# A change to a kernel

A Trainium2 kernel in raw Bass. Each change is traced through the code before it is run; then its result is given, and at the end why.

## The inputs

From the reference program:

~~~python
D_MODEL = 1024
BATCH = 1
SEQ = 256
DEPTH = 2
DEC_BATCH = 8
DEC_SEQ = 4
PAST_LEN = 1024
PAGE_SIZE = 128
HEAD_DIM = 64
MIX_W = D_MODEL
N_HEADS = MIX_W // HEAD_DIM
GLA_HEADS = N_HEADS // 4
GM_HEADS = N_HEADS // 4
SB_HEADS = N_HEADS - GLA_HEADS - GM_HEADS
GLA_W = GLA_HEADS * HEAD_DIM
GM_W = GM_HEADS * HEAD_DIM
SB_W = SB_HEADS * HEAD_DIM
GLA_LOWRANK = 16
GLA_TAU = 16.0
GLA_CHUNK = 64
GM_CHUNK = 128
SB_BLOCK = 128
SB_BIAS_INIT = -6.0
D_FF = ((8 * D_MODEL // 3 + 127) // 128) * 128
N_COND = 9
MACARON_W = 0.5
EPS = 1e-6
IN_COLS = 4 * GLA_W + GLA_LOWRANK + 2 * GM_W + 3 * SB_W
kernel_name = "hymba_gla_gmlp_stickbreak_macaron_decode"
_drawn_inputs = setup_inputs
def setup_inputs(seed: int = 0) -> dict:
    key = jax.random.key(seed)
    ks = jax.random.split(key, 26)
    f32 = jnp.float32
    nrm = lambda k, shape, s: jax.random.normal(k, shape, f32) * s
    n_pages = PAST_LEN // PAGE_SIZE
    n_used = DEC_BATCH * n_pages
    n_pool = n_used + max(1, n_used // 4)
    perm = jax.random.permutation(ks[0], n_pool)
    page_table = perm[:n_used].reshape(DEC_BATCH, n_pages).astype(jnp.int32)
    return {
        "x_prompt": nrm(ks[1], (BATCH, SEQ, D_MODEL), 1.0),
        "x_sample": nrm(ks[2], (DEC_BATCH, DEC_SEQ, D_MODEL), 1.0),
        "c_prompt": nrm(ks[3], (BATCH, D_MODEL), 1.0),
        "c_sample": nrm(ks[4], (DEC_BATCH, D_MODEL), 1.0),
        "cache_sb_k": nrm(ks[5], (DEPTH, n_pool, PAGE_SIZE, SB_HEADS, HEAD_DIM), 1.0),
        "cache_sb_v": nrm(ks[6], (DEPTH, n_pool, PAGE_SIZE, SB_HEADS, HEAD_DIM), 1.0),
        "state_gla": nrm(ks[7], (DEPTH, DEC_BATCH, GLA_HEADS, HEAD_DIM, HEAD_DIM), 1.0),
        "page_table": page_table,
        "cond_w": nrm(ks[8], (DEPTH, D_MODEL, N_COND * D_MODEL), 0.5 * D_MODEL ** -0.5),
        "cond_b": nrm(ks[9], (DEPTH, N_COND * D_MODEL), 0.02),
        "norm_pre": 1.0 + nrm(ks[10], (DEPTH, 3, D_MODEL), 0.05),
        "norm_post": 1.0 + nrm(ks[11], (DEPTH, 3, D_MODEL), 0.05),
        "ffn_w_in": nrm(ks[12], (DEPTH, 2, D_MODEL, 2 * D_FF), D_MODEL ** -0.5),
        "ffn_w_out": nrm(ks[13], (DEPTH, 2, D_FF, D_MODEL), D_FF ** -0.5),
        "mix_w_in": nrm(ks[14], (DEPTH, D_MODEL, IN_COLS), D_MODEL ** -0.5),
        "mix_w_out": nrm(ks[15], (DEPTH, MIX_W, D_MODEL), MIX_W ** -0.5),
        "gla_w_gate2": nrm(ks[16], (DEPTH, GLA_LOWRANK, GLA_W), GLA_LOWRANK ** -0.5),
        "gla_b_gate": nrm(ks[17], (DEPTH, GLA_W), 0.1),
        "gla_norm": 1.0 + nrm(ks[18], (DEPTH, GLA_W), 0.05),
        "gm_ln_w": 1.0 + nrm(ks[19], (DEPTH, GM_W), 0.05),
        "gm_ln_b": nrm(ks[20], (DEPTH, GM_W), 0.02),
        "gm_ws": nrm(ks[21], (DEPTH, GM_HEADS, GM_CHUNK, GM_CHUNK), GM_CHUNK ** -0.5),
        "gm_bs": 1.0 + nrm(ks[22], (DEPTH, GM_HEADS, GM_CHUNK), 0.1),
        "sb_bias": SB_BIAS_INIT + nrm(ks[23], (DEPTH, SB_HEADS), 0.5),
    }
def setup_inputs(seed=0):
    import zlib
    import numpy as np
    out = dict(_drawn_inputs(seed))
    spreads = {}
    factors = {'gla_norm': 17.945,
     'gm_ln_b': 2.938,
     'sb_bias': 38.304,
     'cache_sb_k': 8.0,
     'cache_sb_v': 8.0,
     'gm_bs': 4.346}
    for name, (base, spread) in spreads.items():
        noise = np.random.default_rng([zlib.crc32(name.encode()), seed]).standard_normal(out[name].shape)
        drawn = base * np.exp(spread * noise) if base else spread * noise
        out[name] = __import__('jax').numpy.asarray(drawn.astype(out[name].dtype))
    for name, factor in factors.items():
        out[name] = (out[name] * factor).astype(out[name].dtype)
    return out
~~~

## The kernel

This version passes the check below. Parts that the changes do not touch are left out, as marked.

~~~python
from contextlib import ExitStack
import numpy as np
import concourse.bass as bass
from concourse import mybir
F32 = mybir.dt.float32
F32R = mybir.dt.float32r
I32 = mybir.dt.int32
ALU = mybir.AluOpType
ACT = mybir.ActivationFunctionType
ds = bass.ds
P = 128
# ... lines 12 to 18 stand in the diff
    def at(self, layer, k):
        return layer * self.per_layer + (self.start + k)
def decoder_step(nc, x_prompt, x_sample, c_prompt, c_sample, cache_sb_k, cache_sb_v, state_gla,
# ... lines 22 to 25 left out
    L, NPOOL, PAGE, SBH, HD = cache_sb_k.shape
    D = x_prompt.shape[2]
    NP = x_prompt.shape[1]
    B, TS = x_sample.shape[:2]
# ... lines 30 to 35 stand in the diff
    NPG = page_table.shape[1]
    GH = state_gla.shape[2]
    GW = GH * HD
# ... lines 39 to 43 left out
    PT_ = NP // P
    PR = SBH // 2
    GP = GH // 2
# ... lines 47 to 53 stand in the diff
    N_IN, N_OUT, N_MI, N_MO = FB, 2 * KB, NF // 2, KB // 2
    POS_IN = [0, N_IN + N_OUT + N_MI + N_MO]
    POS_OUT = [N_IN, POS_IN[1] + N_IN]
    POS_MI = N_IN + N_OUT
    POS_MO = POS_MI + N_MI
    NW = POS_OUT[1] + N_OUT
    NCH = 3 * D // 256
# ... lines 61 to 65 left out
    YB_OUT = [0, KB + 2 + N_MO + 2]
    YB_MO = KB + 2
    ctx = ExitStack()
    with ctx:
        sems = []
        def signal(name, per_layer=1, start=0):
            s = Signal(ctx.enter_context(nc.semaphore(name)), per_layer, start)
            sems.append(s)
            return s
        BASE = 16512
        TOP = 229344
        at = [BASE]
        def tile(name, shape, dt=F32, offset=None):
            words = int(np.prod(shape[1:]))
            here = at[0] if offset is None else offset
            t = nc.alloc_sbuf_tensor_at(name, shape, dt, offset=here)
            if offset is None:
                at[0] += -(-words * 4 // 32) * 32
            assert here + words * 4 <= TOP, (name, here, words)
            return t
        raw = tile("raw", [P, 2, 2048])
        w_hi = tile("w_hi", [P, 2, 2048], F32R)
        w_lo = tile("w_lo", [P, 2, 2048], F32R)
        direct = tile("direct", [P, 4, 2048])
        X = tile("X", [P, KB, T])
        y_region = at[0]
        Y = tile("Y", [P, KB, T])
        a_region = at[0]
        a_hi = tile("a_hi", [P, KB, T], F32R)
        a_lo = tile("a_lo", [P, KB, T], F32R)
        a_end = at[0]
        M = tile("M", [P, 3, NF, NC])
        cT = tile("cT", [P, KB, 32])
# ... lines 99 to 106 stand in the diff
        suffix = tile("suffix", [P, P])
        causal = tile("causal", [P, P])
# ... lines 109 to 115 left out
        pages = tile("pages", [1, B * NPG], I32)
# ... lines 117 to 123 left out
        eps = tile("eps", [P, 1])
# ... lines 125 to 132 left out
        xsq = tile("xsq", [P, KB, T], F32, shared)
# ... lines 134 to 136 left out
        at[0] = shared
# ... lines 138 to 141 left out
        gt = [tile(f"gt{i}", [P, GP, T]) for i in range(4)]
# ... lines 143 to 154 left out
        at[0] = g0
# ... lines 156 to 162 left out
        at[0] = a_region
# ... lines 164 to 167 left out
        dm = tile("dm", [P, GP, T])
# ... lines 169 to 177 left out
        PS = ctx.enter_context(nc.psum_tensor("PS", [P, 8, 512], F32))
# ... lines 179 to 181 left out
        lo_done = signal("lo_done", 2 * NW, 4)
        w_used = signal("w_used", NW, 2)
# ... lines 184 to 195 left out
        mod_ready = signal("mod_ready", 3, 1)
        gu_free = signal("gu_free", 2 * (N_IN + 2))
        silu_done = signal("silu_done", 2 * N_IN)
        h_ready = signal("h_ready", 2 * N_IN)
# ... lines 200 to 212 stand in the diff
        lrw_ready = signal("lrw_ready")
        pool_past = signal("pool_past", 7)
# ... lines 215 to 232 left out
        gm_std = signal("gm_std")
# ... lines 234 to 258 left out
        o_std = signal("o_std")
# ... lines 260 to 295 left out
        def _(sp):
            def weights(l, pos, j, slot, parts):
                sp.wait_ge(lo_done.sem, lo_done.at(l, 2 * pos - 2) + 2 * j)
                for h, src in enumerate(parts):
# ... lines 300 to 308 stand in the diff
                weights(l, POS_OUT[n], q, slot, [
                    ffn_w_out[l, n, r * P:(r + k) * P, ds(m * P, P)].rearrange("(k p) c -> p k c", p=P)
# ... lines 311 to 314 left out
            def room(l, dp, c):
                sp.wait_ge(direct_used.sem, direct_used.at(l, dp - 3) + c)
            def cond_load(lc, i, c, slot):
                for k in range(4):
                    r0 = (slot % 2) * (D // 2) + k * P
                    src = cond_w[lc, r0:r0 + P, ds(i * 3 * D + c * 1024 + (slot // 2) * 512, 512)]
                    sp.dma_start(direct[:, slot, 512 * k:512 * k + 512], src).then_inc(direct_in[slot].sem, 16)
            def cond(lc, l, i, c, slot):
                room(l, DP_C[i], c * 4 + slot)
                cond_load(lc, i, c, slot)
# ... lines 325 to 345 stand in the diff
                            ffn_out(l, n, i * 2 + s // 2, s % 2, s % 2, i * 4 + s)
                            cond(*conds_out, i, s)
                    with sp.Fori(NCH // 4, N_OUT // 4) as i:
                        for s in range(4):
                            ffn_out(l, n, i * 2 + s // 2, s % 2, s % 2, i * 4 + s)
                else:
                    with sp.Fori(0, N_OUT // 4) as i:
                        for s in range(4):
                            ffn_out(l, n, i * 2 + s // 2, s % 2, s % 2, i * 4 + s)
            sp.dma_start(pages[:, :], page_table.rearrange("b n -> (b n)").unsqueeze(0)).then_inc(rows_in.sem, 16)
            sp.dma_start(ctok[0:1, :], c_prompt).then_inc(rows_in.sem, 16)
            sp.dma_start(ctok[1:NC, :], c_sample).then_inc(rows_in.sem, 16)
            for layer in range(L):
                for r, n, src in ((V_CB, 72, cond_b[layer].rearrange("(r p) -> r p", p=P)),
# ... lines 360 to 364 left out
                                  (V_LB, 2, gm_ln_b[layer].rearrange("(r p) -> r p", p=P))):
                    sp.dma_start(vrow[r:r + n, layer, :], src).then_inc(rows_in.sem, 16)
# ... lines 367 to 372 stand in the diff
                    cond_load(0, 0, i, s)
            sp.wait_ge(rows_in.sem, ROWS * 16)
            with sp.Fori(0, L) as l:
# ... lines 376 to 383 left out
                    mix(l, mix_w_out, POS_MO, s, s, s * 256)
                page_loop(l, cache_sb_k, DP_K)
# ... lines 386 to 392 stand in the diff
            sp.dma_start(y_sample.rearrange("b t d -> (b t) d"), xtok[0:NS, 2, :]).then_inc(y_out.sem, 16)
            sp.wait_ge(y_out.sem, 48)
        @block.tensor
        def _(pe):
            def products(out, slot, word, src_hi, src_lo, k0, n, begins, ends):
                for i in range(n):
                    at_ = word + i * P
                    whi, wlo = w_hi[:, slot, at_:at_ + P], w_lo[:, slot, at_:at_ + P]
                    hi, lo = src_hi[:, k0 + i, :], src_lo[:, k0 + i, :]
                    pe.matmul(out, whi, hi, start=begins and i == 0, stop=False)
                    pe.matmul(out, whi, lo, start=False, stop=False)
                    last = pe.matmul(out, wlo, hi, start=False, stop=ends and i == n - 1)
                return last
            cond_sums = PS[:, 6:8, :].rearrange("p a b -> p (a b)")
            def cond_chunk(l, x, dp, c, slot):
                k = direct_in[slot]
                pair, half = divmod(slot, 2)
# ... lines 410 to 413 left out
                if half == 0:
                    if l is None:
                        pe.wait_ge(cond_copied.sem, c * 2 + pair + 1)
                    else:
                        pe.wait_ge(cond_copied.sem, cond_copied.at(l, 6 * x - 1 + pair) + c * 2)
# ... lines 419 to 425 left out
            def cond_turn():
# ... lines 427 to 432 stand in the diff
                for h in range(2):
                    pe.wait_ge(lo_done.sem, lo_done.at(l, 2 * pos + h + 1) + 2 * j)
                    if h == 0:
                        pe.wait_ge(gu_free.sem, gu_free.at(l, n * (N_IN + 2) + 1) + j)
                    last = products(PS[:, 2 * h + par, 0:T], par, 1024 * h, a_hi, a_lo, 0, KB, True, True)
                last.then_inc(w_used.sem, 1)
            def out_chunk(l, n, q, s):
                pos = POS_OUT[n]
                par, part, bank = s % 2, s % 2, (s // 2) % 2
                for h, (k, cnt) in enumerate(((0, 6), (6, 5))):
                    pe.wait_ge(lo_done.sem, lo_done.at(l, 2 * pos + h + 1) + 2 * q)
                    last = products(PS[:, bank, 0:T], par, 1024 * h, h_hi, h_lo, 11 * part + k, cnt,
                                    part == 0 and h == 0, part == 1 and h == 1)
                last.then_inc(w_used.sem, 1)
            def ffn(l, n, cond_in, cond_out):
# ... lines 448 to 455 stand in the diff
                with pe.Fori(NCH // 2, NCH // 2 + 3) as i:
# ... lines 457 to 463 left out
                yb = YB_OUT[n]
# ... lines 465 to 495 left out
                group(NG - 1, False, turn=bool(cond_out))
# ... lines 497 to 503 stand in the diff
                return (slice(i * P, i * P + P), P) if i < PT_ else (slice(NP, T), NS)
# ... lines 505 to 520 left out
            for g in range(SG):
                last = pe.matmul(PS[:, 2, g * NS:g * NS + NS],
                                 row_query[:, g, :, :, :, :].rearrange("k a b c d -> k (a b c d)"),
# ... lines 524 to 530 stand in the diff
                for s in range(4):
# ... lines 532 to 534 left out
            with pe.Fori(0, L) as l:
                ffn(l, 0, (0, DP_C[1]), (1, DP_C[2]))
                seam_squares(l, 0)
# ... lines 538 to 549 stand in the diff
                    pe.matmul(PS[:, 7, 0:T], lrw_hi[:, k, :], a_hi[:, k, :], start=k == 0, stop=False)
                    pe.matmul(PS[:, 7, 0:T], lrw_hi[:, k, :], a_lo[:, k, :], start=False, stop=False)
                    last = pe.matmul(PS[:, 7, 0:T], lrw_lo[:, k, :], a_hi[:, k, :], start=False, stop=k == KB - 1)
                last.then_inc(lr_sum.sem, 1)
                pe.wait_ge(mix_evac.sem, mix_evac.at(l, N_MI + 2))
# ... lines 555 to 579 left out
                with pe.Fori(0, SG) as i:
# ... lines 581 to 589 left out
                    def score(n):
                        pe.wait_ge(kt_ready.sem, kt_ready.at(l, n + 1) + 4 * NPG * i)
                        smp, page = divmod(n, NPG)
# ... lines 593 to 717 left out
                for g in range(2):
# ... lines 719 to 724 left out
                    for p in range(2):
                        top = snf[:, 512 * p:512 * p + 512]
                        low = snf[:, 1024 + 256 * p:1024 + 256 * p + 256]
                        pe.matmul(PS[:, p, :], suffix[:, :], top, start=True, stop=False)
                        pe.matmul(PS[:, p, :].rearrange("p (h q) -> p h q", h=2)[:, :, P:NP], ones[:, :],
                                  low, start=False, stop=True)
# ... lines 731 to 745 left out
                with pe.Fori(0, SG) as i:
# ... lines 747 to 752 left out
                    for smp in range(4):
                        for q in range(2):
                            slot = (2 * smp + q) % 4
                            k = direct_in[slot]
                            pe.wait_ge(k.sem, k.at(l, DP_V // 4 + 1 + smp // 2) * 64 + 128 * i)
                            for t in range(4):
                                page = 4 * q + t
# ... lines 760 to 803 left out
        def _(act):
            def split(l, pos, i, s, kind="in"):
                for h, (at_, n) in enumerate(halves(kind)):
                    k = raw_in[s][h]
                    act.wait_ge(k.sem, k.at(l, pos // 2 + 1) * 16 + i * 16)
                    if h == 0:
                        act.wait_ge(w_used.sem, w_used.at(l, pos + s - 1) + 2 * i)
                    act.activation(w_hi[:, s, at_:at_ + n], raw[:, s, at_:at_ + n], ACT.Copy)\
                        .then_inc(hi_done.sem, 1)
            def ffn(l, n, after):
                pos, out = POS_IN[n], POS_OUT[n]
                def silu(j, s):
                    act.wait_ge(w_used.sem, w_used.at(l, pos + 1) + j)
                    act.wait_ge(gu_free.sem, gu_free.at(l, n * (N_IN + 2) + 1) + j)
                    act.activation(sg[:, s, :], PS[:, s, 0:T], ACT.Silu).then_inc(silu_done.sem, 1)
                with act.Fori(0, N_IN // 2 - 1) as i:
                    for s in range(2):
                        split(l, pos, i + 1, s)
                        silu(i * 2 + s, s)
                for s in range(2):
                    split(l, out, 0, s, "out")
# ... lines 825 to 830 stand in the diff
                                   PS[:, s:s + 1, 0:T], ACT.Copy)
                    act.activation(ysq[:, s, :], PS[:, s, 0:T], ACT.Square).then_inc(yb_free.sem, 1)
                with act.Fori(0, KB // 2 - 1) as i:
                    for g in range(2):
                        for s in range(2):
                            split(l, out, 2 * i + 1 + g, s, "out")
                        evac(2 * i + g, g)
# ... lines 838 to 864 stand in the diff
            act.activation(cT[:, :, 0:NC], PS[:, 0, 0:KB * NC].rearrange("p (k c) -> p k c", c=NC), ACT.Copy)
# ... lines 866 to 876 stand in the diff
                act.wait_ge(zeroed.sem, zeroed.at(l, 1))
                act.activation(lrw_hi[:, :, 0:LR], lr_raw[:, :, :], ACT.Copy).then_inc(lrw_round.sem, 1)
                act.sem_inc(mix_evac.sem, 2)
                def mix_read(j, s):
                    act.wait_ge(w_used.sem, w_used.at(l, POS_MI + 1) + j)
                    out = Fm[:, 2 * j:2 * j + 2, :] if isinstance(j, int) else Fm[:, ds(2 * j, 2), :]
                    act.activation(out, PS[:, 2 * s:2 * s + 2, 0:T], ACT.Copy).then_inc(mix_evac.sem, 1)
# ... lines 884 to 891 left out
                act.activation(lr[:, :], PS[0:LR, 7, 0:T], ACT.Copy).then_inc(lr_ready.sem, 1)
                for i in range(3):
                    n = P if i < PT_ else NS
# ... lines 895 to 903 stand in the diff
                act.activation(gt[1][:, :, :], gt[1][:, :, :], ACT.Ln, bias=1.0).then_inc(gate_l.sem, 1)
# ... lines 905 to 907 left out
                act.activation(gt[1][:, :, :], gt[2][:, :, :], ACT.Exp, scale=1.0 / TAU).then_inc(gate_e.sem, 1)
# ... lines 909 to 915 left out
                with act.Fori(0, SG) as i:
# ... lines 917 to 920 left out
                    for n in range(4 * NPG):
                        act.wait_ge(kt_t.sem, kt_t.at(l, n + 1) + 4 * NPG * i)
# ... lines 923 to 925 left out
                    act.activation(z[:, ds(i, 1), 0:NOLD], PS[:, 0:2, :].rearrange("p a b -> p (a b)").unsqueeze(1),
                                   ACT.Identity, scale=HD ** -0.5, bias=row_bias[:, :])
                    act.activation(z[:, ds(i, 1), NOLD:], PS[:, 2:3, 0:NS], ACT.Identity,
# ... lines 929 to 937 stand in the diff
                        act.activation(a, a, ACT.Exp)
                    act.drain()
# ... lines 940 to 944 left out
                for p in range(PR):
                    act.wait_ge(zp_sum.sem, zp_sum.at(l, p + 1))
                    for h in range(2):
                        b_ = sbb[:, 2 * p + h:2 * p + h + 1]
                        act.activation(zp0[:, 2 * p + h, :], PS[:, 6, NP * h:NP * h + NP], ACT.Identity,
                                       scale=HD ** -0.5, bias=b_)
                        last = act.activation(zp1[:, 2 * p + h, :], PS[:, 7, P * h:P * h + P], ACT.Identity,
                                              scale=HD ** -0.5, bias=b_)
# ... lines 953 to 963 left out
                with act.Fori(0, SG) as i:
# ... lines 965 to 972 left out
                    for h in range(2):
                        r = slice(64 * h, 64 * h + 64)
                        for smp in range(4):
                            o = PS[r, 5, smp * P:smp * P + P].rearrange("d (p c) -> d p c", p=PR)
                            at_ = 8 * smp + TS * h
                            act.activation(Y[r, 4:8, ds(i * 4 * TS + (NP + TS * smp), TS)], o[:, :, at_:at_ + TS],
                                           ACT.Copy)
                act.drain()
                act.wait_ge(gla_done.sem, gla_done.at(l, 1))
                act.wait_ge(op_evac.sem, op_evac.at(l, PR))
                act.activation(a_hi[:, :, :], Y[:, :, :], ACT.Copy).then_inc(heads_round.sem, 1)
                act.sem_inc(yb_free.sem, 2)
# ... lines 985 to 999 stand in the diff
                n = P if i < PT_ else NS
# ... lines 1001 to 1004 left out
        def _(dve):
            tt, ts_, stt, cp = dve.tensor_tensor, dve.tensor_scalar, dve.scalar_tensor_tensor, dve.tensor_copy
            def split(l, pos, i, s, kind="in"):
                for h, (at_, n) in enumerate(halves(kind)):
                    dve.wait_ge(hi_done.sem, hi_done.at(l, 2 * (pos + s) + h + 1) + 4 * i)
                    tt(w_lo[:, s, at_:at_ + n], raw[:, s, at_:at_ + n], w_hi[:, s, at_:at_ + n],
                       ALU.subtract).then_inc(lo_done.sem, 1)
# ... lines 1012 to 1014 left out
            def modulation(i, v):
# ... lines 1016 to 1020 left out
                dve.drain()
                stt(m[:, KB:2 * KB, :], m[:, KB:2 * KB, :], 1.0, col(V_PRE + KB * i, KB), ALU.add, ALU.mult)
                stt(m[:, 2 * KB:, :], m[:, 2 * KB:, :], 1.0 if i == 1 else 0.5, col(V_POST + KB * i, KB),
                    ALU.mult, ALU.mult).then_inc(mod_ready.sem, 1)
            def sample(t, k0=0, k1=KB):
                return t[:, k0:k1, NP:T].rearrange("p k (b t) -> p k b t", t=TS)
            def per_sample(i, k0):
# ... lines 1028 to 1064 stand in the diff
                def hidden(j, s):
                    dve.wait_ge(silu_done.sem, silu_done.at(l, n * N_IN + 1) + j)
                    at_ = slice(j, j + 1) if isinstance(j, int) else ds(j, 1)
                    tt(hf[:, s:s + 1, :], sg[:, s:s + 1, :], PS[:, 2 + s:3 + s, 0:T], ALU.mult)\
                        .then_inc(gu_free.sem, 1)
                    dve.drain()
                    cp(h_hi[:, at_, :], hf[:, s:s + 1, :])
                    dve.drain()
                    tt(h_lo[:, at_, :], hf[:, s:s + 1, :], h_hi[:, at_, :], ALU.subtract)\
                        .then_inc(h_ready.sem, 1)
                i_in = 1 if n == 0 else 0
                with dve.Fori(0, NCH // 4) as i:
                    for s in range(4):
                        split(l, pos, i * 2 + (s // 2 + 1), s % 2)
                        hidden(i * 4 + s, s % 2)
                        if s >= 2:
                            copy_sums(direct_used.at(l, DP_C[i_in]), i, s - 2)
                with dve.Fori(NCH // 2, N_IN // 2 - 1) as i:
                    for s in range(2):
                        split(l, pos, i + 1, s)
                        hidden(i * 2 + s, s)
                for s in range(2):
                    split(l, out, 0, s, "out")
                    hidden(N_IN - 2 + s, s)
                dve.wait_ge(cond_t.sem, cond_t.at(l, 1 if n == 0 else 3))
                modulation(i_in, (lambda a, k: vec[:, a:a + k]) if n == 0 else (lambda a, k: vecs[:, L - 1, a:a + k]))
                with dve.Fori(0, KB // 2 - 1) as i:
                    for g in range(2):
                        for s in range(2):
                            split(l, out, 2 * i + 1 + g, s, "out")
                        if n == 0:
# ... lines 1096 to 1104 stand in the diff
            dve.sem_inc(lo_done.sem, 4)
# ... lines 1106 to 1111 stand in the diff
                for g in range(2):
                    src = PS[:, 2 + 2 * i + g, :].rearrange("p (k t) -> p k t", k=4)
                    last = cp(X[:, 4 * g:4 * g + 4, P * i:P * i + n], src[:, :, 0:n])
            last.then_inc(start_copied.sem, 1)
            dve.wait_ge(row_set.sem, 1)
            cp(new_mask[:, :, :], PS[:, 2, 0:SG * NS].rearrange("p (g s) -> p g s", g=SG)).then_inc(row_got.sem, 1)
            dve.wait_ge(c_copied.sem, 1)
            with dve.Fori(0, NCH // 4) as i:
                for pair in range(2):
# ... lines 1121 to 1132 stand in the diff
                    .then_inc(lrw_ready.sem, 1)
                with dve.Fori(0, N_MI // 2 - 1) as i:
# ... lines 1135 to 1138 left out
                dve.wait_ge(mix_evac.sem, mix_evac.at(l, N_MI + 2))
# ... lines 1140 to 1157 left out
                dve.drain()
                ts_(gt[2][:, :, :], gt[0][:, :, :], 0.0, None, ALU.min)
                dve.drain()
                stt(gt[1][:, :, :], gt[2][:, :, :], 2.0, gt[0][:, :, :], ALU.mult, ALU.subtract)\
                    .then_inc(gate_n.sem, 1)
# ... lines 1163 to 1171 stand in the diff
                               vec[:, V_LB + j:V_LB + j + 1], ALU.mult, ALU.add)
                last.then_inc(vn_f.sem, 1)
                dve.wait_ge(gate_l.sem, gate_l.at(l, 1))
                tt(gt[0][:, :, :], gt[2][:, :, :], gt[1][:, :, :], ALU.subtract)
                dve.drain()
# ... lines 1177 to 1179 left out
                dve.drain()
# ... lines 1181 to 1271 left out
                for j in range(GP):
# ... lines 1273 to 1277 left out
                    dve.drain()
# ... lines 1279 to 1283 left out
                    last.then_inc(s0_new.sem, 1)
                    if j == 0:
# ... lines 1286 to 1293 stand in the diff
                    last = stt(Y[:, j, :], gt[0][:, j, :], vec[:, V_GN + j:V_GN + j + 1], Fm[:, GG + j, :],
                               ALU.mult, ALU.mult)
                last.then_inc(gla_done.sem, 1)
                dve.drain()
                dve.wait_ge(z_free.sem, z_free.at(l, SG + 1))
                tt(z[:, :, NOLD:], z[:, :, NOLD:], new_mask[:, :, :], ALU.add)
                dve.drain()
                ts_(sm[:, :, :], z[:, :, :], TOP_Z, None, ALU.min).then_inc(sp_n.sem, 1)
# ... lines 1302 to 1322 left out
                for g in range(2):
# ... lines 1324 to 1331 left out
                    tt(z1.rearrange("p h q -> p (h q)"), z1.rearrange("p h q -> p (h q)"),
                       PS[:, 2, :], ALU.subtract).then_inc(c_sub.sem, 1)
# ... lines 1334 to 1339 left out
                dve.drain()
                dve.wait_ge(heads_round.sem, heads_round.at(l, 1))
# ... lines 1342 to 1354 stand in the diff
                pool.drain()
                return pool.affine_select(out=t, in_=src, compare_op=op, fill=fill, base=base,
# ... lines 1357 to 1398 left out
            def after(sig, l, k):
# ... lines 1400 to 1457 left out
    depth, _, _, sb_heads, hd = a["cache_sb_k"].shape
    batch, seq, d = a["x_prompt"].shape
    dec, dseq, _ = a["x_sample"].shape
# ... lines 1461 to 1473 left out
~~~

## The check

Each version is built for the chip and then run in the instruction-level simulator with its race detector on. The run must end, and the outputs must be finite and agree with the reference within bounds. A version can fail by a data race, a semaphore race, a deadlock, NaN or inf, wrong values, a read of memory that it has not written, or a refusal by the build. The simulator fills memory that was never written with NaN and refuses most reads of bytes that still belong to an earlier tile.

## Change 1, to the kernel above

~~~diff
--- before.py
+++ after.py
@@ -12,7 +12,7 @@
 EPS = 1e-6
 MASKED = -1e30
 TOP_Z = 30.0
-SOFTPLUS_TABLES = "natural_log_exp_and_others"
+LOG_TABLES = "natural_log_exp_and_others"
 class Signal:
     def __init__(self, sem, per_layer, start=0):
         self.sem, self.per_layer, self.start = sem, per_layer, start
@@ -30,6 +30,7 @@
     NS = B * TS
     T = NP + NS
     KB = D // P
+    KP = KB // 2
     FF = ffn_w_out.shape[2]
     FB = FF // P
     NC = 1 + B
@@ -47,7 +48,7 @@
     SG = B // 4
     NOLD = NPG * PAGE
     NKEY = NOLD + NS
-    assert (D, NP, NS, FB, NPG, PAGE, PR, GP, PT_) == (1024, 256, 32, 22, 8, 128, 4, 2, 2)
+    assert (L, D, NP, NS, FB, NPG, PAGE, PR, GP, PT_) == (2, 1024, 256, 32, 22, 8, 128, 4, 2, 2)
     GQ, GK, GV, GG, MU, MV, SK, SQ, SV = 0, 2, 4, 6, 8, 10, 12, 16, 20
     NF = 24
     LRC = 4 * GW
@@ -99,8 +100,7 @@
         vecs = tile("vecs", [P, L, P])
         vec = tile("vec", [P, P])
         V_CB, V_PRE, V_POST, V_GB, V_GN, V_LW, V_LB = 0, 72, 96, 120, 122, 124, 126
-        std = tile("std", [P, T])
-        rstd = tile("rstd", [P, T])
+        rstd = tile("rstd", [P, 2, T])
         ident = tile("ident", [P, P])
         ones = tile("ones", [P, P])
         head_ones = tile("head_ones", [P, P])
@@ -200,13 +200,14 @@
         yb_free = signal("yb_free", 2 * (KB + 2) + (N_MO + 2))
         ssy_done = signal("ssy_done", 3)
         std_y = signal("std_y", 3)
-        x_upd = signal("x_upd", 3 * KB)
-        x_sq = signal("x_sq", 3 * KB, KB)
+        x_upd = signal("x_upd", 3 * KP)
+        x_sq = signal("x_sq", 3 * KP, KP)
+        x_scaled = signal("x_scaled", 3, 1)
         ssx_done = signal("ssx_done", 3, 1)
         std_x = signal("std_x", 3)
-        a_f32 = signal("a_f32", 3 * KB)
-        a_round = signal("a_round", 3 * KB)
-        a_ready = signal("a_ready", 3 * KB)
+        a_f32 = signal("a_f32", 3 * KP)
+        a_round = signal("a_round", 3 * KP)
+        a_ready = signal("a_ready", 3 * KP)
         mix_evac = signal("mix_evac", N_MI + 2)
         zeroed = signal("zeroed", 2)
         lrw_round = signal("lrw_round")
@@ -300,9 +301,10 @@
                     n = src.shape[1] * src.shape[2]
                     dst = raw[:, slot, 1024 * h:1024 * h + n].rearrange("p (k c) -> p k c", c=P)
                     sp.dma_start(dst, src).then_inc(raw_in[slot][h].sem, 16)
-            def ffn_in(l, n, j, slot):
-                cols = [ffn_w_in[l, n, :, ds(j * P + h * FF, P)] if not isinstance(j, int)
-                        else ffn_w_in[l, n, :, j * P + h * FF:j * P + h * FF + P] for h in (0, 1)]
+            def ffn_in(l, n, j, slot, source=None):
+                source = l if source is None else source
+                cols = [ffn_w_in[source, n, :, ds(j * P + h * FF, P)] if not isinstance(j, int)
+                        else ffn_w_in[source, n, :, j * P + h * FF:j * P + h * FF + P] for h in (0, 1)]
                 weights(l, POS_IN[n], j, slot, [c.rearrange("(k p) c -> p k c", p=P) for c in cols])
             def ffn_out(l, n, m, part, slot, q):
                 rows = [(11 * part, 6), (11 * part + 6, 5)]
@@ -325,21 +327,23 @@
             def page_loop(l, cache, dp):
                 with sp.Fori(0, NPC // 4) as i:
                     for q in range(4):
+                        _, found = nc.values_load_multi_w_load_instructions(
+                            pages[0:1, ds(i * 16 + 4 * q, 4)], engines=[sp.engine], min_val=0,
+                            max_val=NPOOL - 1,
+                            skip_runtime_bounds_check_because="the table holds the pool's page numbers")
                         room(l, dp, i * 4 + q)
-                        for t in range(4):
-                            page = sp.value_load(pages[0:1, ds(i * 16 + 4 * q + t, 1)], min_val=0,
-                                                 max_val=NPOOL - 1)
+                        for t, page in enumerate(found):
                             src = cache[l, ds(page, 1), :, :, :].rearrange("o s h d -> s (o h d)")
                             sp.dma_start(direct[:, q, 512 * t:512 * t + 512], src)\
                                 .then_inc(direct_in[q].sem, 16)
             def ffn(l, n, conds_in, conds_out):
                 with sp.Fori(0, NCH // 4) as i:
                     for s in range(4):
-                        ffn_in(l, n, i * 4 + s, s % 2)
+                        ffn_in(l, n, i * 4 + (s + 2), s % 2)
                         cond(*conds_in, i, s)
-                with sp.Fori(0, (N_IN - NCH) // 2) as i:
+                with sp.Fori(NCH // 2 + 1, N_IN // 2) as i:
                     for s in range(2):
-                        ffn_in(l, n, i * 2 + s + NCH, s)
+                        ffn_in(l, n, i * 2 + s, s)
                 if conds_out:
                     with sp.Fori(0, NCH // 4) as i:
                         for s in range(4):
@@ -367,6 +371,8 @@
             for i in range(PT_):
                 sp.dma_start(xtok[:, i, :], x_prompt[0, i * P:i * P + P, :]).then_inc(rows_in.sem, 16)
             sp.dma_start(xtok[0:NS, 2, :], x_sample.rearrange("b t d -> (b t) d")).then_inc(rows_in.sem, 16)
+            for s in range(2):
+                ffn_in(0, 0, s, s)
             with sp.Fori(0, NCH // 4) as i:
                 for s in range(4):
                     sp.wait_ge(direct_used.sem, i * 4 + s + 1)
@@ -386,7 +392,11 @@
                 page_loop(l, cache_sb_v, DP_V)
                 for s in range(2):
                     mix(l, mix_w_out, POS_MO, 2 + s, s, (2 + s) * 256)
+                for s in range(2):
+                    ffn_in(l, 1, s, s)
                 ffn(l, 1, (L - 1, l, 0), None)
+                for s in range(2):
+                    ffn_in(l + 1, 0, s, s, source=L - 1)
             sp.wait_ge(out_copied.sem, 1)
             for i in range(PT_):
                 sp.dma_start(y_prompt[0, i * P:i * P + P, :], xtok[:, i, :]).then_inc(y_out.sem, 16)
@@ -427,6 +437,24 @@
                 for q in range(NCH // 2):
                     last = pe.transpose(cond_sums[:, q * P:q * P + P], crow[:, q * P:q * P + P], ident[:, :])
                 last.then_inc(cond_t.sem, 1)
+            def paired_products(s, banks, pair_ready):
+                for k in range(KB):
+                    if k % 2 == 0:
+                        pair_ready(k // 2)
+                    for h in range(2):
+                        at_ = 1024 * h + k * P
+                        whi, wlo = w_hi[:, s, at_:at_ + P], w_lo[:, s, at_:at_ + P]
+                        out = PS[:, banks[h], 0:T]
+                        pe.matmul(out, whi, a_hi[:, k, :], start=k == 0, stop=False)
+                        pe.matmul(out, whi, a_lo[:, k, :], start=False, stop=False)
+                        last = pe.matmul(out, wlo, a_hi[:, k, :], start=False, stop=k == KB - 1)
+                return last
+            def first_step(l, n, i):
+                pos = POS_IN[n]
+                pe.wait_ge(lo_done.sem, lo_done.at(l, 2 * pos + 2) + 8 * i)
+                pe.wait_ge(gu_free.sem, gu_free.at(l, n * (N_IN + 2) + 1) + 4 * i)
+                paired_products(0, (0, 2), lambda k: pe.wait_ge(a_ready.sem, a_ready.at(l, 2 * n * KP + k + 1)))\
+                    .then_inc(w_used.sem, 1)
             def in_step(l, n, j, s):
                 pos = POS_IN[n]
                 par = s % 2
@@ -448,8 +476,9 @@
                 with pe.Fori(0, NCH // 4) as i:
                     for s in range(4):
                         if s == 0:
-                            pe.wait_ge(a_ready.sem, a_ready.at(l, (2 * n + 1) * KB))
-                        in_step(l, n, i * 4 + s, s)
+                            first_step(l, n, i)
+                        else:
+                            in_step(l, n, i * 4 + s, s)
                         if s == 0:
                             pe.wait_ge(mod_ready.sem, mod_ready.at(l, cond_in[0]))
                         cond_chunk(l, *cond_in, i, s)
@@ -497,7 +526,8 @@
                 squares(2 * NG - 1, 1, ends=True).then_inc(ssy_done.sem, 1)
             def seam_squares(l, seam):
                 for k in range(KB):
-                    pe.wait_ge(x_sq.sem, x_sq.at(l, seam * KB + k + 1))
+                    if k % 2 == 0:
+                        pe.wait_ge(x_sq.sem, x_sq.at(l, seam * KP + k // 2 + 1))
                     last = pe.matmul(PS[:, 4, 0:T], ones[:, :], xsq[:, k, :], start=k == 0, stop=k == KB - 1)
                 last.then_inc(ssx_done.sem, 1)
             def token_tile(i):
@@ -524,7 +554,7 @@
                                  neg_mask_s[:, :], start=True, stop=True)
             last.then_inc(row_set.sem, 1)
             for k in range(KB):
-                pe.wait_ge(x_sq.sem, k + 1)
+                pe.wait_ge(x_sq.sem, k // 2 + 1)
                 last = pe.matmul(PS[:, 4, 0:T], ones[:, :], xsq[:, k, :], start=k == 0, stop=k == KB - 1)
             last.then_inc(ssx_done.sem, 1)
             with pe.Fori(0, NCH // 4) as i:
@@ -538,12 +568,16 @@
                 with pe.Fori(0, N_MI // 2) as i:
                     for s in range(2):
                         if s == 0:
-                            pe.wait_ge(a_ready.sem, a_ready.at(l, 2 * KB))
-                        for h in range(2):
-                            pe.wait_ge(lo_done.sem, lo_done.at(l, 2 * POS_MI + h + 1 + 2 * s) + 4 * i)
-                            if h == 0:
-                                pe.wait_ge(mix_evac.sem, mix_evac.at(l, s + 1) + 2 * i)
-                            last = products(PS[:, 2 * s + h, 0:T], s, 1024 * h, a_hi, a_lo, 0, KB, True, True)
+                            pe.wait_ge(lo_done.sem, lo_done.at(l, 2 * POS_MI + 2) + 4 * i)
+                            pe.wait_ge(mix_evac.sem, mix_evac.at(l, 1) + 2 * i)
+                            last = paired_products(0, (0, 1), lambda k: pe.wait_ge(
+                                a_ready.sem, a_ready.at(l, KP + k + 1)))
+                        else:
+                            for h in range(2):
+                                pe.wait_ge(lo_done.sem, lo_done.at(l, 2 * POS_MI + h + 3) + 4 * i)
+                                if h == 0:
+                                    pe.wait_ge(mix_evac.sem, mix_evac.at(l, 2) + 2 * i)
+                                last = products(PS[:, 2 + h, 0:T], 1, 1024 * h, a_hi, a_lo, 0, KB, True, True)
                         last.then_inc(w_used.sem, 1)
                 pe.wait_ge(lrw_ready.sem, lrw_ready.at(l, 1))
                 for k in range(KB):
@@ -825,6 +859,7 @@
                     silu(N_IN - 2 + s, s)
                 act.drain()
                 act.sem_inc(yb_free.sem, 2)
+                act.preload_act_table_set(LOG_TABLES)
                 def evac(m, s):
                     act.wait_ge(w_used.sem, w_used.at(l, out + 2) + 2 * m)
                     act.activation(Y[:, ds(m, 1), :] if not isinstance(m, int) else Y[:, m:m + 1, :],
@@ -838,27 +873,35 @@
                 for s in range(2):
                     split(l, out, KB - 1, s, "out")
                 evac(KB - 2, 0)
-                if after is not None:
-                    for s in range(2):
-                        split(l, after, 0, s)
+                split(*after, 0, 0)
                 evac(KB - 1, 1)
+                split(*after, 0, 1)
+            def rsqrt(out, mean, scale):
+                act.activation(out, mean, ACT.Ln, scale=scale, bias=eps[:, :])
+                act.drain()
+                return act.activation(out, out, ACT.Exp, scale=-0.5)
+            def scale_prompt(p, pair):
+                for kb in (2 * pair, 2 * pair + 1):
+                    last = act.activation(Y[:, kb, 0:NP], X[:, kb, 0:NP], ACT.Copy, scale=M[:, p, KB + kb, 0:1])
+                return last
             def seam_post(l, k):
                 act.wait_ge(ssy_done.sem, ssy_done.at(l, k + 1))
-                act.activation(std[:, :], PS[:, 5, 0:T], ACT.Sqrt, scale=1.0 / D, bias=eps[:, :])\
-                    .then_inc(std_y.sem, 1)
-                for kb in range(KB):
-                    act.wait_ge(x_upd.sem, x_upd.at(l, k * KB + kb + 1))
-                    act.activation(xsq[:, kb, :], X[:, kb, :], ACT.Square).then_inc(x_sq.sem, 1)
+                rsqrt(rstd[:, 0, :], PS[:, 5, 0:T], 1.0 / D).then_inc(std_y.sem, 1)
+                for j in range(KP):
+                    act.wait_ge(x_upd.sem, x_upd.at(l, k * KP + j + 1))
+                    act.activation(xsq[:, 2 * j:2 * j + 2, :], X[:, 2 * j:2 * j + 2, :], ACT.Square)\
+                        .then_inc(x_sq.sem, 1)
+                    last = scale_prompt((k + 1) % 3, j)
+                last.then_inc(x_scaled.sem, 1)
             def pre(l, p):
                 act.wait_ge(ssx_done.sem, ssx_done.at(l, p))
-                act.activation(std[:, :], PS[:, 4, 0:T], ACT.Sqrt, scale=1.0 / D, bias=eps[:, :])\
-                    .then_inc(std_x.sem, 1)
-                if p == 0:
-                    for s in range(2):
-                        split(l, POS_IN[0], 0, s)
-                for kb in range(KB):
-                    act.wait_ge(a_f32.sem, a_f32.at(l, p * KB + kb + 1))
-                    act.activation(a_hi[:, kb, :], Y[:, kb, :], ACT.Copy).then_inc(a_round.sem, 1)
+                rsqrt(rstd[:, 1, :], PS[:, 4, 0:T], 1.0 / D).then_inc(std_x.sem, 1)
+                for j in range(KP):
+                    act.wait_ge(a_f32.sem, a_f32.at(l, p * KP + j + 1))
+                    for kb in (2 * j, 2 * j + 1):
+                        act.activation(a_hi[:, kb, 0:NP], Y[:, kb, 0:NP], ACT.Identity, bias=M[:, p, kb, 0:1])
+                    act.activation(a_hi[:, 2 * j:2 * j + 2, NP:T], Y[:, 2 * j:2 * j + 2, NP:T], ACT.Copy)\
+                        .then_inc(a_round.sem, 1)
             act.wait_ge(rows_in.sem, ROWS * 16)
             act.activation(ctok[:, :], ctok[:, :], ACT.Silu).then_inc(c_silu.sem, 1)
             act.wait_ge(tposed.sem, 1)
@@ -866,11 +909,19 @@
             act.activation(vecs[:, :, :], PS[:, 1, 0:L * P].rearrange("p (k c) -> p k c", c=P), ACT.Copy)\
                 .then_inc(c_copied.sem, 1)
             act.wait_ge(start_copied.sem, 1)
-            for kb in range(KB):
-                act.activation(xsq[:, kb, :], X[:, kb, :], ACT.Square).then_inc(x_sq.sem, 1)
+            for j in range(KP):
+                act.activation(xsq[:, 2 * j:2 * j + 2, :], X[:, 2 * j:2 * j + 2, :], ACT.Square)\
+                    .then_inc(x_sq.sem, 1)
+            act.preload_act_table_set(LOG_TABLES)
+            for s in range(2):
+                split(0, POS_IN[0], 0, s)
+            act.wait_ge(mod_ready.sem, 1)
+            for j in range(KP):
+                last = scale_prompt(0, j)
+            last.then_inc(x_scaled.sem, 1)
             with act.Fori(0, L) as l:
                 pre(l, 0)
-                ffn(l, 0, POS_MI)
+                ffn(l, 0, (l, POS_MI))
                 seam_post(l, 0)
                 pre(l, 1)
                 act.wait_ge(small_in.sem, small_in.at(l, 1) * 64)
@@ -895,9 +946,8 @@
                     act.wait_ge(kv_t.sem, kv_t.at(l, 2 * i + 1))
                     act.activation(kst[0:n, i, :], PS[0:n, 2, :], ACT.Copy).then_inc(kv_k.sem, 1)
                 act.wait_ge(var_sum.sem, var_sum.at(l, 1))
-                act.activation(std[:, :], PS[:, 6, 0:T], ACT.Sqrt, scale=1.0 / GW, bias=eps[:, :])\
-                    .then_inc(gm_std.sem, 1)
-                act.preload_act_table_set(SOFTPLUS_TABLES)
+                act.preload_act_table_set(LOG_TABLES)
+                rsqrt(rstd[:, 0, :], PS[:, 6, 0:T], 1.0 / GW).then_inc(gm_std.sem, 1)
                 act.wait_ge(gate_n.sem, gate_n.at(l, 1))
                 act.activation(gt[1][:, :, :], gt[1][:, :, :], ACT.Exp)
                 act.drain()
@@ -929,9 +979,8 @@
                                    scale=HD ** -0.5, bias=row_bias[:, :]).then_inc(z_free.sem, 1)
                 act.activation(Fm[:, GG:GG + 2, :], Fm[:, GG:GG + 2, :], ACT.Silu).then_inc(g_silu.sem, 1)
                 act.wait_ge(oss_sum.sem, oss_sum.at(l, 1))
-                act.activation(gt[2][:, :, :], PS[:, 6:8, 0:T], ACT.Sqrt, scale=1.0 / HD, bias=eps[:, :])\
-                    .then_inc(o_std.sem, 1)
-                act.preload_act_table_set(SOFTPLUS_TABLES)
+                act.preload_act_table_set(LOG_TABLES)
+                rsqrt(gt[2][:, :, :], PS[:, 6:8, 0:T], 1.0 / HD).then_inc(o_std.sem, 1)
                 def log1p_exp(k, parts):
                     act.wait_ge(sp_n.sem, sp_n.at(l, k))
                     for a in parts:
@@ -985,15 +1034,16 @@
                 for j in range(N_MO):
                     if j < 2:
                         split(l, POS_MO, 1, j % 2)
-                    else:
-                        split(l, POS_IN[1], 0, j % 2)
+                    elif j == 2:
+                        split(l, POS_IN[1], 0, 0)
                     act.wait_ge(w_used.sem, w_used.at(l, POS_MO + j + 1))
                     act.activation(Y[:, 2 * j:2 * j + 2, :], PS[:, 2 * (j % 2):2 * (j % 2) + 2, 0:T], ACT.Copy)
                     act.activation(ysq[:, 2 * (j % 2):2 * (j % 2) + 2, :], PS[:, 2 * (j % 2):2 * (j % 2) + 2, 0:T],
                                    ACT.Square).then_inc(yb_free.sem, 1)
+                split(l, POS_IN[1], 0, 1)
                 seam_post(l, 1)
                 pre(l, 2)
-                ffn(l, 1, None)
+                ffn(l, 1, (l + 1, POS_IN[0]))
                 seam_post(l, 2)
             act.wait_ge(out_t.sem, 1)
             for i in range(3):
@@ -1028,37 +1078,45 @@
                 return M[:, i, k0:k0 + KB, 1:NC].unsqueeze(3).to_broadcast([P, KB, B, TS])
             def over_blocks(row, n=KB):
                 return row.unsqueeze(1).to_broadcast([P, n, T])
-            def seam_post(l, k):
+            def gate_prompt(k, kb0, kb1):
+                for kb in range(kb0, kb1):
+                    ts_(Y[:, kb, 0:NP], Y[:, kb, 0:NP], M[:, k, 2 * KB + kb, 0:1], None, ALU.mult)
+            def scale_samples(p):
+                tt(sample(Y), sample(X), per_sample(p, KB), ALU.mult)
+            def seam_post(l, k, yb, gated, after):
+                dve.wait_ge(yb_free.sem, yb_free.at(l, yb))
+                gate_prompt(k, gated, KB)
+                tt(sample(Y), sample(Y), per_sample(k, 2 * KB), ALU.mult)
+                dve.drain()
                 dve.wait_ge(std_y.sem, std_y.at(l, k + 1))
-                dve.reciprocal(rstd[:, :], std[:, :])
-                dve.drain()
-                tt(Y[:, :, :], Y[:, :, :], over_blocks(rstd[:, :]), ALU.mult)
-                dve.drain()
-                tt(sample(Y), sample(Y), per_sample(k, 2 * KB), ALU.mult)
-                dve.drain()
-                tt(sample(X), sample(X), sample(Y), ALU.add)
-                for kb in range(KB):
-                    stt(X[:, kb, 0:NP], Y[:, kb, 0:NP], M[:, k, 2 * KB + kb, 0:1], X[:, kb, 0:NP],
-                        ALU.mult, ALU.add).then_inc(x_upd.sem, 1)
+                for j in range(KP):
+                    y, x = Y[:, 2 * j:2 * j + 2, :], X[:, 2 * j:2 * j + 2, :]
+                    tt(y, y, over_blocks(rstd[:, 0, :], 2), ALU.mult)
+                    dve.drain()
+                    tt(x, x, y, ALU.add).then_inc(x_upd.sem, 1)
+                dve.drain()
+                scale_samples((k + 1) % 3)
+                split(*after, 0, 1)
             def pre(l, p):
+                dve.wait_ge(x_scaled.sem, x_scaled.at(l, p))
                 dve.wait_ge(std_x.sem, std_x.at(l, p + 1))
-                dve.reciprocal(rstd[:, :], std[:, :])
-                dve.drain()
-                tt(Y[:, :, :], X[:, :, :], over_blocks(rstd[:, :]), ALU.mult)
-                dve.drain()
-                tt(sample(Y), sample(Y), per_sample(p, KB), ALU.mult)
-                dve.drain()
-                tt(sample(Y), sample(Y), per_sample(p, 0), ALU.add)
-                for kb in range(KB):
-                    ts_(Y[:, kb, 0:NP], Y[:, kb, 0:NP], M[:, p, KB + kb, 0:1], M[:, p, kb, 0:1],
-                        ALU.mult, ALU.add).then_inc(a_f32.sem, 1)
-                dve.drain()
-                if p == 0:
-                    for s in range(2):
-                        split(l, POS_IN[0], 0, s)
-                for kb in range(KB):
-                    dve.wait_ge(a_round.sem, a_round.at(l, p * KB + kb + 1))
-                    tt(a_lo[:, kb, :], Y[:, kb, :], a_hi[:, kb, :], ALU.subtract).then_inc(a_ready.sem, 1)
+                def low(j):
+                    dve.wait_ge(a_round.sem, a_round.at(l, p * KP + j + 1))
+                    for kb in (2 * j, 2 * j + 1):
+                        stt(a_lo[:, kb, 0:NP], Y[:, kb, 0:NP], M[:, p, kb, 0:1], a_hi[:, kb, 0:NP],
+                            ALU.add, ALU.subtract)
+                    tt(a_lo[:, 2 * j:2 * j + 2, NP:T], Y[:, 2 * j:2 * j + 2, NP:T],
+                       a_hi[:, 2 * j:2 * j + 2, NP:T], ALU.subtract).then_inc(a_ready.sem, 1)
+                for j in range(KP):
+                    y = Y[:, 2 * j:2 * j + 2, :]
+                    tt(y, y, over_blocks(rstd[:, 1, :], 2), ALU.mult)
+                    dve.drain()
+                    tt(sample(Y, 2 * j, 2 * j + 2), sample(Y, 2 * j, 2 * j + 2),
+                       M[:, p, 2 * j:2 * j + 2, 1:NC].unsqueeze(3).to_broadcast([P, 2, B, TS]), ALU.add)\
+                        .then_inc(a_f32.sem, 1)
+                    if j:
+                        low(j - 1)
+                low(KP - 1)
             def ffn(l, n, after):
                 pos, out = POS_IN[n], POS_OUT[n]
                 dve.sem_inc(gu_free.sem, 2)
@@ -1096,9 +1154,9 @@
                             copy_sums(direct_used.at(l, DP_C[2]), i, g)
                 for s in range(2):
                     split(l, out, KB - 1, s, "out")
-                if after is not None:
-                    for s in range(2):
-                        split(l, after, 0, s)
+                dve.wait_ge(yb_free.sem, yb_free.at(l, YB_OUT[n] + 2 + KB - 2))
+                gate_prompt(2 * n, 0, KB - 2)
+                split(*after, 0, 0)
                 if n == 0:
                     dve.wait_ge(cond_t.sem, cond_t.at(l, 2))
                     modulation(2, lambda a, k: vec[:, a:a + k])
@@ -1106,6 +1164,8 @@
             dve.sem_inc(w_used.sem, 2)
             dve.sem_inc(direct_used.sem, 4)
             dve.sem_inc(cond_copied.sem, 2)
+            for s in range(2):
+                split(0, POS_IN[0], 0, s)
             dve.wait_ge(tposed.sem, 1)
             for i in range(3):
                 n = P if i < PT_ else NS
@@ -1121,12 +1181,14 @@
                     copy_sums(4, i, pair)
             dve.wait_ge(cond_t.sem, 1)
             modulation(0, lambda a, k: vecs[:, 0, a:a + k])
+            dve.drain()
+            scale_samples(0)
             with dve.Fori(0, L) as l:
                 dve.drain()
                 cp(vec[:, :].unsqueeze(1), vecs[:, ds(l, 1), :])
                 pre(l, 0)
-                ffn(l, 0, POS_MI)
-                seam_post(l, 0)
+                ffn(l, 0, (l, POS_MI))
+                seam_post(l, 0, YB_OUT[0] + 2 + KB, KB - 2, (l, POS_MI))
                 pre(l, 1)
                 dve.wait_ge(lrw_round.sem, lrw_round.at(l, 1))
                 tt(lrw_lo[:, :, 0:LR], lr_raw[:, :, :], lrw_hi[:, :, 0:LR], ALU.subtract)\
@@ -1163,9 +1225,7 @@
                 values(1)
                 values(2)
                 dve.wait_ge(gm_std.sem, gm_std.at(l, 1))
-                dve.reciprocal(rstd[:, :], std[:, :])
-                dve.drain()
-                tt(dm[:, :, :], dm[:, :, :], over_blocks(rstd[:, :], GP), ALU.mult)
+                tt(dm[:, :, :], dm[:, :, :], over_blocks(rstd[:, 0, :], GP), ALU.mult)
                 dve.drain()
                 for j in range(GP):
                     last = ts_(dm[:, j, :], dm[:, j, :], vec[:, V_LW + j:V_LW + j + 1],
@@ -1286,8 +1346,6 @@
                         spread(1)
                 dve.wait_ge(o_std.sem, o_std.at(l, 1))
                 dve.wait_ge(g_silu.sem, g_silu.at(l, 1))
-                dve.reciprocal(gt[2][:, :, :], gt[2][:, :, :])
-                dve.drain()
                 tt(gt[0][:, :, :], gt[0][:, :, :], gt[2][:, :, :], ALU.mult)
                 dve.drain()
                 for j in range(GP):
@@ -1342,13 +1400,12 @@
                 tt(a_lo[:, :, :], Y[:, :, :], a_hi[:, :, :], ALU.subtract).then_inc(heads_ready.sem, 1)
                 for s in range(2):
                     split(l, POS_MO, 1, s)
-                for s in range(2):
-                    split(l, POS_IN[1], 0, s)
-                seam_post(l, 1)
+                split(l, POS_IN[1], 0, 0)
+                seam_post(l, 1, YB_MO + 2 + N_MO, 0, (l, POS_IN[1]))
                 pre(l, 2)
                 dve.wait_ge(outs_done.sem, outs_done.at(l, 1))
-                ffn(l, 1, None)
-                seam_post(l, 2)
+                ffn(l, 1, (l + 1, POS_IN[0]))
+                seam_post(l, 2, YB_OUT[1] + 2 + KB, KB - 2, (l + 1, POS_IN[0]))
         @block.gpsimd
         def _(pool):
             def select(t, src, pattern, op, base, cm, fill):
~~~

### Trace

1. The diff, in order.
   - Table name renamed. `KP = KB // 2` = 4. The shape assert gains L = 2. `std` removed, `rstd` becomes [P, 2, T].
   - `x_upd`, `x_sq`, `a_f32`, `a_round`, `a_ready` count pairs. `x_scaled` added, start 1.
   - SP: `ffn_in` gets `source`. The first two chunks of each FFN load earlier, loop bounds shift, and page numbers load four at a time.
   - PE: `paired_products` and `first_step` wait per pair, on banks 0/2 or 0/1. The squares wait per pair.
   - ACT: Sqrt becomes Ln and Exp in `rsqrt`. `scale_prompt` writes Y. Prologue splits are placed after the squares of X.
   - DVE: reciprocals go. `gate_prompt` and `scale_samples` added. `seam_post` and `pre` work per pair. Prologue splits are placed before the wait on `tposed`.

2. SP loads. Do the shifted loops cover every chunk once? NCH = 3*1024/256 = 12 and N_IN = 22. The early loads take j = 0, 1. The first loop has i = 0..2, s = 0..3, j = i*4+s+2: first trip 2..5, middle 6..9, last 10..13. The second loop runs i = 7..10, so j = 14..21. All 22 are covered, in slot j%2. For layer 1, `source=L - 1` reads layer 1 while the counters use l+1 = 2, so the final dummy load stays inside the tensor.

3. Can the prologue loads begin? `ffn_in(0, 0, s, s)` waits on `lo_done.at(0, -2) + 2*j` = 2 for j = 0 and 4 for j = 1. DVE issues `dve.sem_inc(lo_done.sem, 4)` before its new splits. The loads can run, whatever those splits do.

4. PE counts. `first_step` waits on `lo_done.at(l, 2*pos+2)+8*i`. For j = 0, 4, 8 that adds 0, 8, 16 to 2*pos+2, which is both halves of each chunk. `gu_free` adds 4*i, equal to j. Banks (0, 2) match `2 * h + par` at par 0. In mix, s = 0 uses banks 0/1 and waits on `mix_evac.at(l, 1)+2*i`; s = 1 uses 2/3 with h+3 in `lo_done`. `a_ready` offsets are 0, 4 and 8 for p = 0, 1, 2, the last at 12 = 3*KP. These counts agree. Two accumulation groups interleave but sit in different banks, and the Trainium skill's PSUM page makes the first-matmul clear per bank.

5. Does `gate_prompt(2 * n, 0, KB - 2)` touch blocks not yet evacuated? It waits on `yb_free.at(l, YB_OUT[n] + 2 + KB - 2)`: two free increments plus six evacuations, m = 0..5. It changes kb = 0..5 exactly. The other two blocks wait for the full `2 + KB` in `seam_post`. ACT squares from PSUM rather than from Y, so early gating does not spoil `ysq`.

6. Do `scale_prompt` and DVE collide in Y? ACT waits for `x_upd` pair j+1, incremented by `tt(x, x, y, ALU.add)`, the last DVE access to that pair before scaling. ACT then writes columns 0:256, while `scale_samples` writes 256:288. `pre` waits for `x_scaled`: start 1 plus p, so 1, 2, 3 in layer 0 and 4 at layer 1 entry, against one prologue increment and three per layer. The multipliers M[:, (k+1)%3] are formed in the preceding FFN. Closed.

7. Prologue of ACT, in queue order: wait `rows_in`, Silu of `ctok`, `act.wait_ge(tposed.sem, 1)`, copies of cT and vecs, then `act.wait_ge(start_copied.sem, 1)`. Only afterwards come four squares of X, the table preload, and `split(0, POS_IN[0], 0, s)`. ACT's split is where `.then_inc(hi_done.sem, 1)` stands.

8. Prologue of DVE, in queue order: four `sem_inc` lines, then the added `for s in range(2): split(0, POS_IN[0], 0, s)`, then `dve.wait_ge(tposed.sem, 1)`, the six copies into X, and `last.then_inc(start_copied.sem, 1)`. The first wait of DVE's split is `hi_done.at(0, 2*(0+0)+0+1) + 0`, one more than the start value. The declaration of `hi_done` is left out, but its start cannot lower this below 1 unless it were negative, and all DVE uses require an ACT split's increment for the first half chunk.

9. Could another increment let DVE through? The four `sem_inc` calls name `lo_done`, `w_used`, `direct_used` and `cond_copied`, not `hi_done`. The ACT prologue is printed whole from cT to the layer loop and increments `hi_done` only in the split. Could ACT be let through instead? The printed increment of `start_copied` is the one behind DVE's splits. An engine's queue holds later instructions behind a blocked wait; the Trainium skill's PSUM page calls the ScalarE and VectorE queues strict FIFO. Thus DVE waits at `hi_done` for ACT, and ACT waits at `start_copied` for DVE.

10. Is this timing dependent? With `rows_in` and `tposed` satisfied and raw loaded, neither wait can be met: `hi_done` stays at its initial value and `start_copied` at 0. In the earlier code the first splits stood inside `pre(l, 0)`, beyond `start_copied` on both engines. The move put them on opposite sides of it.

11. Remaining places. At the mix seam, ACT splits `POS_IN[1]` slot 0 at j = 2 and slot 1 after j = 3, both before its `seam_post`; DVE takes slot 0 before and slot 1 after its own `seam_post`, so no similar cycle forms. The early load into raw might meet a prologue tile overlaid there, but the placement of `xtok` is in lines left out. `rsqrt` on nonnegative means plus eps gives finite values.

12. Weighed: the crossed waits of steps 7 to 9 lie in straight-line prologue code and hold on every schedule. The raw overlay is only an unprinted possibility. The forecast is a hang before layer 0 begins, with DVE at its first split and ACT at `start_copied`.

Verdict before the run: it deadlocks (chance of passing: 3 in 100).

### Result

The version deadlocked.

~~~text
DeadlockException: Deadlock detected!
simulate(): machine quiescent with 56 timeline(s) still parked — deadlock:
  core 0 I-1855: parked on SemWait { wait: SyncWait { sync_type: semaphore, id: 119, ant_name: Some("start_copied"), wait_mode: sem_ge_imm, wait_value: Some(1), wait_reg: None }, receive_overhead_ns: 29 }
  core 0 I-5923: parked on SemWait { wait: SyncWait { sync_type: semaphore, id: 119, ant_name: Some("start_copied"), wait_mode: sem_ge_imm, wait_value: Some(1), wait_reg: None }, receive_overhead_ns: 8 }
[cut]
~~~

## Trying a fix

Steps 7 to 9 found this fault: the message parks two timelines on `start_copied` at value 1, the increment queued behind DVE's prologue splits. A repair can put those splits after that increment; moving DVE's side leaves ACT's order and its early splits as the change intends.

~~~diff
--- before.py
+++ after.py
@@ -1165,6 +1165,4 @@
             dve.sem_inc(direct_used.sem, 4)
             dve.sem_inc(cond_copied.sem, 2)
-            for s in range(2):
-                split(0, POS_IN[0], 0, s)
             dve.wait_ge(tposed.sem, 1)
             for i in range(3):
@@ -1174,4 +1172,6 @@
                     last = cp(X[:, 4 * g:4 * g + 4, P * i:P * i + n], src[:, :, 0:n])
             last.then_inc(start_copied.sem, 1)
+            for s in range(2):
+                split(0, POS_IN[0], 0, s)
             dve.wait_ge(row_set.sem, 1)
             cp(new_mask[:, :, :], PS[:, 2, 0:SG * NS].rearrange("p (g s) -> p g s", g=SG)).then_inc(row_got.sem, 1)
~~~

DVE now copies X and signals `start_copied` before its first `hi_done` wait. ACT can then square X and split, needing only the raw loads and the two `w_used` increments already given. The counts of `lo_done` stay the same. The remaining risk is a fault the hang hid: `scale_samples` writes Y in `seam_post`, and `pre(l, 1)` and `pre(l, 2)` read it with no drain between. The unprinted prologue overlays also weigh a little. Chance of passing: 68 in 100.

The patched version failed with a data race.

~~~text
RaceCondition: Single-core race (core 0)
READ(Y_54) without proper synchronization with prior op WRITE(Y_54) which is DVE instruction #218, but this READ is only synchronized with DVE instructions through #217.
Prior Instruction I-7664 : DVE TensorTensor out=[dt.float32@Y_54_set+256:[[2304, 128], [288, 8], [1, 32]]] in=[dt.float32@X_53_set+256:[[2304, 128], [288, 8], [1, 32]], dt.float32@M_57_set+289:[[648, 128], [9, 8], [1, 8], [0, 4]]] op=AluOpType.mult 
Current Instruction I-7675 : DVE TensorTensor wait:S[std_x]>=R[DVE_tmp_7517] out=[dt.float32@Y_54_set:[[2304, 128], [1, 576]]] in=[dt.float32@Y_54_set:[[2304, 128], [1, 576]], dt.float32@rstd_61_set+288:[[576, 128], [0, 2], [1, 288]]] op=AluOpType.mult 
~~~

### A second try, on top of the first

The run shows the first fault gone and a hidden one in its place. The message sets a write of `Y_54` by DVE against a later DVE read of it. The write takes X from column 256 and M at 289: with M rows of 9, row 32 is the second part (8) of index 1 (24), so it is `scale_samples(1)` in `seam_post(l, 0)`. The read multiplies two blocks of Y by `rstd` at 288, the first pair in `pre(l, 1)`. Change 1 set the sample scaling last, after the `dve.drain()`. The `std_x` wait reaches back only to `x_upd`, which precedes it, and `split` adds no drain. The repair has to complete the scaling first. A drain straight after `scale_samples` in `seam_post` covers all seams; the prologue call already meets one at the loop head.

~~~diff
--- before.py
+++ after.py
@@ -1097,4 +1097,5 @@
                 dve.drain()
                 scale_samples((k + 1) % 3)
+                dve.drain()
                 split(*after, 0, 1)
             def pre(l, p):
~~~

The drain finishes the sample columns before `pre` multiplies whole pairs, for the seams into p = 1 and p = 2; at p = 0 the loop head already drains. No count and no wait changes, so no deadlock can come from it. The risk left is a further fault behind this one, such as the reads of dm and `gt[0]` that lost the drain after a reciprocal. Their `gm_std` and `o_std` waits likely follow sums of the same data, so this weighs little. Chance of passing: 80 in 100.

The patched version passed the check.

The last run confirms both repairs together: the hang was gone in the run before, and the Y race is gone now; the patched version was not run on a chip. The moved splits and the drain cure both faults and keep the change. They give up DVE's early place for the splits, and the drain holds the split of slot 1 until the scaling is done. A drain at the head of `pre` is another place. The dm and `gt[0]` risk guessed at left-out lines and did not show.

## Why change 1 failed

The rule for the hang is that an increment queued behind a blocked wait on the same engine cannot be issued. It comes from the code and from the strict FIFO order of the two queues that step 9 cites. Before the change both engines' first splits stood in `pre(l, 0)`, behind the copies into X. A chip would hang too, because no increment of either semaphore lies ahead of the waits (not run).

The second fault has its own rule: a DVE read of what DVE wrote needs a drain or a wait that counts the write. A wait on another engine orders the two only if that engine's increment depends on the write. Before the change the scaling stood in `pre`, between two drains. The Trainium skill's Vector engine page reports stale reads between consecutive DVE operations, and none after one intervening DVE operation. The `split` stands between here, so a wrong value on a chip is not shown.

The trace in hindsight. The forecast of a deadlock was right. Steps 7 to 9 decided it, by setting both prologues in queue order and finding no other `hi_done` or `start_copied` increment. Step 8 rested on the left-out declaration of `hi_done`, and step 11's raw overlay on left-out placement.

Step 11 is false in one detail: DVE takes "slot 1 after its own `seam_post`". The call `split(*after, 0, 1)` is the last line inside `seam_post`, behind the scaling that the second try calls last, and the finding there stands.

Step 6 closed Y between ACT and DVE. It did not examine `scale_samples` followed by DVE's own read in `pre`, and the first try's run failed there. The patched version passes with the drain, and no run showed a fault from the raw overlay.

To carry over. When first-iteration work is moved out of a loop into two engines' prologues, list each engine's waits and increments in order. Check that neither engine's moved wait stands before the increment the other needs in order to reach its matching step. When a write moves past a drain, check the same engine's next read of it as well.
